# A change to a kernel

A Trainium2 kernel in raw Bass. Each change is traced through the code before it is run; then its result is given, and at the end why.

## The inputs

From the reference program:

~~~python
D_MODEL = 1024
BATCH = 1
SEQ = 512
DEPTH = 1
NSA_HEADS = 8
NSA_KV_GROUPS = 2
NSA_HEAD_DIM = 64
NSA_WIDTH = NSA_HEADS * NSA_HEAD_DIM
NSA_KV_WIDTH = NSA_KV_GROUPS * NSA_HEAD_DIM
CMP_LEN = 32
CMP_STRIDE = 16
CMP_HIDDEN = 256
SEL_BLOCK = 64
SEL_TOPN = 16
WINDOW = 512
Q_BLOCK = 128
ROPE_THETA = 500000.0
ROPE_DIM = NSA_HEAD_DIM // 4
RET_HEADS = 4
RET_QK_DIM = 128
RET_V_DIM = 256
RET_QK_WIDTH = RET_HEADS * RET_QK_DIM
RET_V_WIDTH = RET_HEADS * RET_V_DIM
RET_CHUNK = 128
RET_ROPE_BASE = 10000.0
RMS_EPS = 1e-6
GN_EPS = 1e-6
PROJ_SIZES = (
    NSA_WIDTH,
    NSA_KV_WIDTH,
    NSA_KV_WIDTH,
    NSA_KV_WIDTH,
    NSA_KV_WIDTH,
    NSA_KV_WIDTH,
    NSA_KV_WIDTH,
    NSA_HEADS * 3,
    NSA_WIDTH,
    RET_QK_WIDTH,
    RET_QK_WIDTH,
    RET_V_WIDTH,
    RET_V_WIDTH,
    D_MODEL,
    D_MODEL,
)
PROJ_TOTAL = sum(PROJ_SIZES)
D_MIX = 2 * D_MODEL
ATTN_WIDTH = D_MIX // 2
SB_HEAD_DIM = 64
SB_HEADS = ATTN_WIDTH // SB_HEAD_DIM
SB_BLOCK = 128
def setup_inputs(seed=0):
    out = dict(first_inputs(seed))
    for name, value in second_inputs(seed + 1).items():
        if name != "x":
            out[name + "_2"] = value
    return out
def setup_inputs(seed=0):
    import zlib
    import numpy as np
    out = dict(_drawn_inputs(seed))
    spreads = {}
    factors = {'b_nsa_gate': 7.661,
     'cmp_pe_k': 8.0,
     'cmp_pe_v': 8.0,
     'ffn1_pre_g_2': 5.284,
     'ffn1_post_g_2': 7.416,
     'mix_pre_g_2': 3.578,
     'conv_b_2': 4.508,
     'd_skip_2': 24.848,
     'ssd_norm_g_2': 6.818,
     'attn_norm_g_2': 7.096,
     'mix_post_g_2': 4.838,
     'xa_pre_g_2': 5.901,
     'mem_g_2': 3.881,
     'xa_post_g_2': 23.727,
     'ffn2_pre_g_2': 105.152,
     'ffn2_post_g_2': 198.532}
    for name, (base, spread) in spreads.items():
        noise = np.random.default_rng([zlib.crc32(name.encode()), seed]).standard_normal(out[name].shape)
        drawn = base * np.exp(spread * noise) if base else spread * noise
        out[name] = __import__('jax').numpy.asarray(drawn.astype(out[name].dtype))
    for name, factor in factors.items():
        out[name] = (out[name] * factor).astype(out[name].dtype)
    return out
~~~

## The kernel

This version passes the check below. Parts that the changes do not touch are left out, as marked.

~~~python
import itertools
from contextlib import ExitStack
import numpy as np
import concourse.bass as bass
from concourse import mybir
F32 = mybir.dt.float32
F32R = mybir.dt.float32r
ACT = mybir.ActivationFunctionType
ALU = mybir.AluOpType
AX = mybir.AxisListType.X
P = 128
S = 512
SC = S // P
# ... lines 14 to 21 left out
NSA_HEADS, NSA_GROUPS, DH = 8, 2, 64
NSA_PAIRS = NSA_HEADS // 2
NSA_SCALE = DH ** -0.5
# ... lines 25 to 27 left out
SB_PAIRS = 8
SSD_HEADS, SSD_P, SSD_N = 16, 64, 128
# ... lines 30 to 33 left out
XA_HEADS, XA_DH = 4, 256
# ... lines 35 to 40 left out
PARAMS = [("g_pre", DK), ("g_post", DK), ("g_ffn1_pre", DK), ("g_ffn1_post", DK), ("g_mix_pre", DK),
          ("g_attn", DK), ("g_ssd", DK), ("g_mix_post", DK), ("g_xa_pre", DK), ("g_mem", DK),
          ("g_xa_post", DK), ("g_ffn2_pre", DK), ("g_ffn2_post", DK), ("conv_b", CONV_TILES),
          ("conv_w", CONV_K * CONV_TILES), ("d_skip", DK), ("gate_b", 24), ("dt_b", SSD_HEADS),
          ("a_log", SSD_HEADS), ("pe_k", 32), ("pe_v", 32)]
# ... lines 46 to 51 left out
CONSTS = [("ident", P), ("ones", P), ("ones_ret", P), ("nsa_rot", P), ("causal", P), ("sb_mask", P),
          ("upper_incl", P), ("later", P), ("cmp_mask", SC * 32), ("cmp_keep", SC * 32)]
# ... lines 54 to 102 left out
OUT2 = [("a", m) for m in range(5)] + [("s", m) for m in range(5)] + [(half, m) for m in range(5, DK) for half in "as"]
BRANCH = {"out1": 0, "ffn1_down": 1, "out2": 2, "xa_o": 3, "ffn2_down": 4}
assert SLOT0["xa_v"] % 2 == 0 and HI_RING % 2 == 0 and RAW_RING % 2 == 0
ROWS = {n: j for j, n in enumerate(("pre", "post0", "post0_late", "pre0", "post1", "post1_late", "pre1", "attn", "ssd0",
# ... lines 107 to 125 left out
def tokens(h):
    return slice(h * HALF, (h + 1) * HALF)
def chunks(h):
    return slice(0, SC) if h is None else slice(h * SC // 2, (h + 1) * SC // 2)
def square_at(name, m, h):
    return m if h != 1 else DK + m - (DK - TAIL[name])
def wait_apart(eng, sem, value, seen):
    eng.wait_ge(sem, value)
    eng.sem_inc(seen, 1)
class Chain:
    def __init__(self, eng, sem):
        self.eng, self.sem, self.k = eng, sem, 0
# ... lines 138 to 141 left out
def block_program(nc, xT, mem_t, w_all, params, consts, rope, decay, w_gate, w_dt, w1k, w1v, w2k, w2v, out_t):
    ctx = ExitStack()
    with ctx:
        sems = {}
        def sem(name):
            if name not in sems:
                sems[name] = ctx.enter_context(nc.semaphore(name))
            return sems[name]
# ... lines 150 to 167 left out
        def place(name, shape, off, dt=F32):
            size = int(np.prod(shape[1:])) * 4
            assert arena0 + off * 1024 + size <= arena_end, (name, off, size, (arena_end - arena0) / 1024)
            return nc.alloc_sbuf_tensor_at(name, shape, dt, offset=arena0 + int(off * 1024))
# ... lines 172 to 174 left out
        def const(name):
            return CO[:, CCOL[name][0]:CCOL[name][1]]
        ACC = [ctx.enter_context(nc.psum_tensor(f"acc{b}", [P, S], F32)) for b in range(2)]
        PS = [ctx.enter_context(nc.psum_tensor(f"bank{b}", [P, S], F32)) for b in range(6)]
# ... lines 179 to 194 left out
        W2 = {"k": place("cmp_w2_k", [P, 2, DH], 101), "v": place("cmp_w2_v", [P, 2, DH], 101.5)}
        KCT = place("cmp_keys", [P, 2, 32], 112)
        VCT = place("cmp_values", [P, 2, DH], 112.25)
# ... lines 198 to 229 left out
        MGL = place("merged_lo", [P, 8, S], 32, F32R)
        MGH = place("merged_hi", [P, 8, S], 74, F32R)
        AH = place("ffn_hi", [P, FK, S], 32, F32R)
        AL = place("ffn_lo", [P, FK, S], 76, F32R)
        QKV = place("sb_qkv", [P, SB_RING * 3, S], 32)
        OSB = place("sb_out", [P, 8, S], 80)
        BVT = place("sb_v_tokens", [P, SC, P], 123)
        ATQ = place("sb_out_square", [P, S], 125)
        SBT = place("sb_weights_t", [P, 5, S], 104)
        SBV = place("sb_suffixed", [P, 3, S], 96)
        OSH = [place("sb_hi_a", [P, 2, S], 123, F32R), place("sb_hi_b", [P, 3, S], 56, F32R),
               place("sb_hi_c", [P, 4, S], 32, F32R)]
        OSL = place("sb_lo", [P, 8, S], 80, F32R)
        XB = place("ssd_xbc", [P, 8, S], 56)
        ZS = place("ssd_z", [P, 8, S], 32)
        XT = place("ssd_x_late", [P, 4, S], 72)
        BTK = place("ssd_b_tokens", [P, 2, SC, P], 96)
        CBM = place("ssd_cb", [P, 2, SC, P], 100)
# ... lines 248 to 254 stand in the diff
        WDR = place("dt_w_raw", [P, DK, SSD_HEADS], 111.5)
        WDH = place("dt_w_hi", [P, DK, SSD_HEADS], 112, F32R)
        WDL = place("dt_w_lo", [P, DK, SSD_HEADS], 112.5, F32R)
        DTX = place("dt_in", [P, SC, SSD_HEADS], 113.5)
        DTL = place("dt_log", [P, SC, SSD_HEADS], 113.75)
        DT = place("dt", [P, SC, SSD_HEADS], 114)
        ADT = place("a_dt", [P, SC, SSD_HEADS], 114.25)
        DEND = place("decay_to_end", [P, SC, SSD_HEADS], 114.5)
        CDEC = place("chunk_decay", [P, SC, SSD_HEADS], 114.75)
        EAL = place("a_exp", [P, SSD_HEADS], 113)
        YSH = [place("ssd_hi_a", [P, 4, S], 64, F32R), place("ssd_hi_b", [P, 4, S], 72, F32R)]
        YSL = [place("ssd_lo_a", [P, 4, S], 16, F32R), place("ssd_lo_b", [P, 4, S], 24, F32R)]
        XQ = place("xa_q", [P, 8, S], 32)
        XKT = place("xa_k", [P, 8, MEM], 48)
        MR = place("mem_raw", [P, DK, MEM], 48)
        MH = place("mem_hi", [P, DK, MEM], 96, F32R)
        ML = place("mem_lo", [P, DK, MEM], 104, F32R)
        MSQ = place("mem_square_sum", [P, MEM], 112)
# ... lines 273 to 278 left out
        CNM = place("xa_neg_max", [P, SC], 114.25)
        CSU = place("xa_sums", [P, SC], 114.5)
        CSR = place("xa_sum_recip", [P, SC], 114.75)
        ident, ones, ones_ret = const("ident"), const("ones"), const("ones_ret")
# ... lines 283 to 290 left out
        s_rsum, s_rroot = sem("row_summed"), sem("row_rooted")
# ... lines 292 to 313 left out
        def hidden_keys(b):
            return const("sb_mask").unsqueeze(1).broadcast_to([P, 1 if b < 2 else 2, P])
        def row_exp(n):
            return EV[:, n % 2, :]
# ... lines 318 to 340 left out
        def _(sp):
# ... lines 342 to 359 left out
            load_x(5, 6, 7)
            sp.dma_start(CO[:], consts).then_inc(s_in, 16)
            load_stage("nsa_rope", 3, 4)
            sp.dma_start(ROPE_N[:], rope[:, 0:2, :]).then_inc(s_in, 16)
            sp.dma_start(WGR[:], w_gate).then_inc(s_in, 16)
            load_stage("nsa_rope", 4)
            sp.dma_start(ROPE_R[:], rope[:, 2:4, :]).then_inc(s_late["rope_ret"], 16)
            load_stage("nsa_plain")
            for t in ("k", "v"):
                sp.dma_start(W1[t][:], w1k if t == "k" else w1v).then_inc(s_late["cmp_w"], 16)
                sp.dma_start(W2[t][:], w2k if t == "k" else w2v).then_inc(s_late["cmp_w"], 16)
            for name in ("ret_in", "z_ret", "z_nsa", "merge", "out1", "ffn1_up",
                         "ffn1_down", "sb_qkv", "sb_mix", "ssd_z", "out2", "xa_q", "xa_k", "xa_v", "xa_o", "ffn2_up",
                         "ffn2_down"):
                load_stage(name)
            for h in range(2):
                for k in range(DK):
                    sp.wait_ge(s_x, (8 + h) * DK + k + 1)
                    sp.dma_start(out_t[:, k, tokens(h)], X[:, k, tokens(h)]).then_inc(s_out, 16)
# ... lines 379 to 385 stand in the diff
                pool.wait_ge(sem("ret_decayed"), h * SC)
                pool.dma_start(RDEC[:], decay[:, h, :]).then_inc(s_late["decay"], 16)
            def residual_squares(b):
                for h in range(2):
                    for k in range(DK):
                        n, cols = (2 * b + h) * DK + k, tokens(h)
                        wait_apart(pool, s_asq, n + 1, sem("pool_seen"))
                        if k == 0:
                            nc.gpsimd.tensor_copy(SSQ[:, cols], SQB[:, 0, cols]).then_inc(s_aadd, 1)
                        else:
                            pool.wait_ge(s_aadd, n)
                            nc.gpsimd.tensor_tensor(SSQ[:, cols], SSQ[:, cols], SQB[:, k % 2, cols], ALU.add).then_inc(
                                s_aadd, 1)
            residual_squares(0)
            residual_squares(1)
            pool.dma_start(WDR[:], w_dt).then_inc(s_late["dt_w"], 16)
            def keep_later(view, op, blocks):
                return nc.gpsimd.affine_select(out=view, in_=view, compare_op=op, fill=0.0, base=0,
                                               pattern=[[0, blocks], [1, P]], channel_multiplier=-1)
            def attn_square(p):
                wait_apart(pool, sem("attn_squared"), p + 1, sem("pool_seen"))
                if p == 0:
                    nc.gpsimd.tensor_copy(SSQ[:], ATQ[:]).then_inc(sem("attn_added"), 1)
                else:
                    pool.wait_ge(sem("attn_added"), p)
# ... lines 411 to 423 stand in the diff
                    if n:
                        pool.wait_ge(s_rsum, ROWS["ssd0"] + 1)
                    nc.gpsimd.tensor_copy(SSQ[:], SQ[:, n % 2, :]).then_inc(s_yadd, 1)
# ... lines 427 to 442 stand in the diff
            pool.dma_start(MR[:], mem_t).then_inc(s_late["mem"], 16)
            for k in range(DK):
                wait_apart(pool, s_msq, k + 1, sem("pool_seen"))
                if k == 0:
                    nc.gpsimd.tensor_copy(MSQ[:], SQ[:, 0, 0:MEM]).then_inc(s_madd, 1)
                else:
                    pool.wait_ge(s_madd, k)
                    nc.gpsimd.tensor_tensor(MSQ[:], MSQ[:], SQ[:, k % 2, 0:MEM], ALU.add).then_inc(s_madd, 1)
            residual_squares(2)
            residual_squares(3)
        @block.scalar
        def _(act):
            A = nc.scalar.activation
            nc.scalar.sem_inc(sem("sb_out"), 1)
            def split_hi(c):
                nb = WIDTH[c]
                act.wait_ge(s_raw[c % RAW_RING], 16 * (c // RAW_RING + 1))
                if c >= HI_RING:
                    act.wait_ge(s_used, c - HI_RING + 1)
                A(WH[:, c % HI_RING, 0:nb * P], WR[:, c % RAW_RING, 0:nb * P], ACT.Copy).then_inc(s_hi, 1)
# ... lines 463 to 478 left out
            def product_hi(j, dst, n=S):
                act.wait_ge(s_pr, j + 1)
                A(dst, PR[:, j % 2, 0:n], ACT.Copy).then_inc(s_ph, 1)
# ... lines 482 to 484 left out
            def row_root(name, bank=5, dim=D, at=chunks(None)):
                act.wait_ge(s_rsum, ROWS[name] + 1)
                A(RQ[:, at], PS[bank][:, at], ACT.Sqrt, scale=1.0 / dim, bias=EPS).then_inc(s_rroot, 1)
            def squared(name, m, h=None):
                cols = slice(0, S) if h is None else tokens(h)
# ... lines 490 to 493 left out
            def gained(name, gain, m, h=None):
                cols = slice(0, S) if h is None else tokens(h)
                bank = acc_bank(name, m) if h is None else tail_bank(name, m, h)
                ins = A(FO[:, m, cols], bank[:, cols], ACT.Copy, scale=par(gain, m))
# ... lines 498 to 525 left out
            def boundary(b, name, gain, next_gain, following):
                slots = tail_slots(name)
                row_root(f"post{b}", at=chunks(0))
                for h in range(2):
                    for k in range(DK):
                        n, cols = (2 * b + h) * DK + k, tokens(h)
                        act.wait_ge(s_x, n + 1)
                        A(HH[:, k, cols], X[:, k, cols], ACT.Copy, scale=par(next_gain, k)).then_inc(s_bh, 1)
# ... lines 534 to 551 left out
                act.wait_ge(s_spread, ROWS[f"pre{b}"] + 1)
                A(RP[:], PS[3][:], ACT.Copy).then_inc(s_rp, 1)
            def plain(name, dst, n=S):
                stage(name, lambda t: A(dst[:, t, :], acc(name, t)[:, 0:n], ACT.Copy).then_inc(s_acc, 1))
            def start_hi(*ks):
                for k in ks:
                    act.wait_ge(s_xin[k], 16 if k else 32)
                    A(HH[:, k, :], X[:, k, :], ACT.Copy, scale=par("g_pre", k)).then_inc(s_bh, 1)
# ... lines 560 to 575 left out
            A(WGH[:], WGR[:], ACT.Copy).then_inc(sem("gate_w_hi"), 1)
            row_root("pre")
            def nsa_rope_tile(t):
# ... lines 579 to 581 left out
                A(ev("nsa_rope", t), acc("nsa_rope", t), ACT.Copy).then_inc(s_acc, 1)
# ... lines 583 to 586 left out
            act.wait_ge(s_spread, ROWS["pre"] + 1)
            A(RP[:], PS[4][:], ACT.Copy).then_inc(s_rp, 1)
# ... lines 589 to 595 left out
            A(IDR[:], ident, ACT.Copy)
            A(CAR[:], const("causal"), ACT.Copy)
            A(CMR[:], const("cmp_mask"), ACT.Copy).then_inc(sem("nsa_masks"), 1)
# ... lines 599 to 602 left out
            def ret_in_leaves(p, s):
# ... lines 604 to 609 left out
                A(dst, ACC[(TILE0["ret_in"] + s) % 2][:], ACT.Copy).then_inc(s_acc, 1)
            for p in range(NSA_PAIRS):
                for i in range(SC):
                    u, kw = p * SC + i, (i + 1) * P
                    act.wait_ge(sem("nsa_sel_max"), u + 1)
                    for hh in range(2):
                        A(PB[:, hh, 0:kw], PS[hh][:, 0:kw], ACT.Exp, bias=NM[:, 2 + hh:3 + hh], scale=NSA_SCALE,
                          accum_out=SU[:, 2 + hh:3 + hh])
                    act.wait_ge(sem("nsa_win_max"), u + 1)
                    for hh in range(2):
                        A(PB[:, 2 + hh, 0:kw], PS[2 + hh][:, 0:kw], ACT.Exp, bias=NM[:, 4 + hh:5 + hh], scale=NSA_SCALE,
                          accum_out=SU[:, 4 + hh:5 + hh])
                    for hh in range(2):
                        ins = A(PC[:, hh, 0:N_CMP], PS[4][:, 32 * hh:32 * hh + N_CMP], ACT.Exp, bias=NM[:, hh:hh + 1],
                                scale=NSA_SCALE)
                    ins.then_inc(sem("nsa_exp"), 1)
                    act.wait_ge(sem("nsa_sel_turned"), u + 1)
                    for hh in range(2):
                        ins = A(PTS[:, hh, 0:i + 1, :], PS[hh][:, 0:kw].rearrange("p (c t) -> p c t", t=P), ACT.Copy)
# ... lines 629 to 631 left out
                    elif p:
                        act.wait_ge(sem("nsa_pv"), p * SC)
                        A(OA[:, p - 1, :], PS[5][:], ACT.Copy).then_inc(sem("nsa_out"), 1)
# ... lines 635 to 637 left out
            A(OA[:, NSA_PAIRS - 1, :], PS[5][:], ACT.Copy).then_inc(sem("nsa_out"), 1)
            ret_in_leaves(NSA_PAIRS - 1, 3)
            act.wait_ge(sem("ret_roped"), 2 + 8)
            for h in range(RET_HEADS):
# ... lines 642 to 644 left out
                for e in range(2):
                    A(ORT[:, h * 2 + e, :], PS[3 + e][:], ACT.Copy).then_inc(sem("ret_out"), 1)
                split_hi(SLOT0["z_ret"] + 2 * h + AHEAD)
                act.wait_ge(sem("ret_var"), h + 1)
                A(TA[:], PS[1][:], ACT.Sqrt, bias=EPS).then_inc(sem("ret_root"), 1)
# ... lines 650 to 659 left out
            def merge_tile(t):
# ... lines 661 to 663 left out
                else:
                    act.wait_ge(s_acc, TILE0["merge"] + t)
                    A(ev("merge", t), acc("merge", t), ACT.Copy).then_inc(s_acc, 1)
# ... lines 667 to 677 left out
                        A(ev(up, t), ev(up, t), ACT.Silu).then_inc(sem("gate_made"), 1)
                stage(up, tile, 2, s_acc)
                branch(f"ffn{n}_down", f"g_ffn{n}_post")
            ffn(1)
            boundary(1, "ffn1_down", "g_ffn1_post", "g_mix_pre", "sb_qkv")
            base = SLOT0["sb_qkv"]
            for s in range(COUNT["sb_qkv"]):
                if s >= 2:
                    split_hi(base + s + AHEAD)
                if s == 3:
                    act.wait_ge(s_late["dt_w"], 16)
                    A(WDH[:], WDR[:], ACT.Copy).then_inc(sem("dt_w_hi"), 1)
                    A(EAL[:], par("a_log", 0, SSD_HEADS), ACT.Exp).then_inc(sem("a_exp"), 1)
                if s == 9:
                    act.wait_ge(sem("dt_in"), 1)
                    A(DTL[:], DTX[:], ACT.Abs).then_inc(sem("dt_log"), 1)
                    act.wait_ge(sem("dt_log"), 1)
                    A(DTL[:], DTL[:], ACT.Exp, scale=-1.0).then_inc(sem("dt_log"), 1)
                    act.wait_ge(sem("dt_log"), 2)
# ... lines 697 to 702 stand in the diff
                A(sb_tmp(b), PS[b][:], ACT.Abs).then_inc(sem("sb_log"), 1)
            def sb_neg_exp(p, b):
                act.wait_ge(sem("sb_log"), sb_step(p, "abs", b))
                A(sb_tmp(b), sb_tmp(b), ACT.Exp, scale=-1.0).then_inc(sem("sb_log"), 1)
            def sb_log(p, b):
                act.wait_ge(sem("sb_log"), sb_step(p, "exp", b))
                A(sb_tmp(b), sb_tmp(b), ACT.Ln, bias=1.0).then_inc(sem("sb_log"), 1)
            def sb_exp(p, b):
                if p == 0 and b == 0:
                    act.wait_ge(sem("sb_last_keys"), 1)
                act.wait_ge(sem("sb_scanned"), p * 5 + b + 1)
                A(sb_tmp(b), sb_suffixed(b), ACT.Exp, scale=-1.0).then_inc(sem("sb_exp"), 1)
            def sb_turned(p, b):
                act.wait_ge(sem("sb_turned"), p * 5 + b + 1)
                A(SBT[:, b, :], PS[b][:], ACT.Copy).then_inc(sem("sb_early_t"), 1)
            def out_square(p):
                if p:
                    act.wait_ge(sem("attn_added"), p)
                act.wait_ge(sem("sb_out"), p + 2)
# ... lines 722 to 729 left out
            def chain_to_log(p, slots):
                nonlocal nxt
                for what, b in SB_ORDER:
                    if (what, b) == ("log", 0) and p:
                        act.wait_ge(sem("sb_pv"), p)
                        A(OSB[:, p - 1, :], PS[5][:], ACT.Copy).then_inc(sem("sb_out"), 1)
# ... lines 736 to 744 left out
            for p in range(SB_PAIRS):
# ... lines 746 to 749 left out
                if p + 1 < SB_PAIRS:
# ... lines 751 to 755 left out
            act.wait_ge(sem("sb_pv"), SB_PAIRS)
            A(OSB[:, SB_PAIRS - 1, :], PS[5][:], ACT.Copy).then_inc(sem("sb_out"), 1)
            out_square(SB_PAIRS - 1)
            for t in range(4, CONV_TILES):
                conv_silu(t)
            for g in range(2):
                act.wait_ge(sem("ssd_bt"), g + 1)
                A(BTK[:, g], PS[3 + g][:].rearrange("p (c n) -> p c n", c=SC), ACT.Copy).then_inc(sem("ssd_b_tokens"), 1)
            def z_silu(t):
                act.wait_ge(s_acc, TILE0["ssd_z"] + t + 1)
                A(ZS[:, t, :], ZS[:, t, :], ACT.Silu).then_inc(sem("z_silu"), 1)
            z_silu(0)
            row_root("attn", 1)
            split_hi(nxt)
            nxt += 1
            act.wait_ge(s_spread, ROWS["attn"] + 1)
            A(ATTN_RS, PS[2][:], ACT.Copy).then_inc(sem("mixer_rstd"), 1)
            split_hi(nxt)
            nxt += 1
# ... lines 775 to 784 stand in the diff
                    act.wait_ge(s_yadd, n - 1)
                A(SQ[:, n % 2, :], ssd_x(n), ACT.Square).then_inc(s_ysq, 1)
# ... lines 787 to 792 stand in the diff
                    y_square(n - 1)
                if n == 5:
                    row_root("ssd0", 3, D // 2)
                if n == 6:
                    act.wait_ge(s_spread, ROWS["ssd0"] + 1)
                    A(SSD_RS, ACC[(TILE0["out2"] + 1) % 2][:], ACT.Copy).then_inc(sem("mixer_rstd"), 1)
                for name in MIXER.get(n, ()):
                    mixer_hi(name)
                split_hi(nxt)
                nxt += 1
                if n < 7:
                    decay_exps(n + 1)
                for u in {0: (1, 2), 2: (3, 4), 4: (5, 6), 5: (7,)}.get(n, ()):
                    z_silu(u)
            y_square(7)
            split_hi(nxt)
            row_root("ssd1", 1, D // 2)
            for name in MIXER[8]:
                mixer_hi(name)
# ... lines 812 to 831 left out
            for t in range(XA_K_TILES):
# ... lines 833 to 836 left out
                A(XKT[:, t, :], acc("xa_k", t)[:, 0:MEM], ACT.Copy).then_inc(s_acc, 1)
            def xa_exps(h):
                act.wait_ge(sem("xa_max"), h + 1)
                for i in range(SC):
                    A(CP[:, i, :], PS[1 + i // 2][:, (i % 2) * MEM:(i % 2 + 1) * MEM], ACT.Exp,
                      bias=CNM[:, i:i + 1], scale=XA_DH ** -0.5, accum_out=CSU[:, i:i + 1]).then_inc(sem("xa_exp"), 1)
            def xa_softmax(h):
# ... lines 844 to 847 left out
                A(CVT[:, h % 2], acc("xa_v", h)[:].rearrange("p (c f) -> p c f", c=2), ACT.Copy).then_inc(s_acc, 1)
                split_hi(c + 1 + AHEAD)
            def xa_head(h, more):
                for mc in range(2):
                    act.wait_ge(sem("xa_turned"), h * 2 + mc + 1)
                    A(CPT[:, mc, :], PS[3 + mc][:], ACT.Copy).then_inc(sem("xa_probs_t"), 1)
# ... lines 854 to 868 left out
        def _(dve):
# ... lines 870 to 872 left out
            V.sem_inc(s_fsq, EV_RING)
            V.sem_inc(sem("ret_roped"), 2)
            V.sem_inc(sem("conv_sum"), 2)
            V.sem_inc(sem("ssd_done"), 1)
# ... lines 877 to 911 left out
            def row_rstd(name, at=chunks(None)):
                dve.wait_ge(s_rroot, ROWS[name] + 1)
                V.reciprocal(RC[:, at], RQ[:, at]).then_inc(s_rcol, 1)
            def add_square(name, m, h=None):
                n, cols = SQUARES0[name] + square_at(name, m, h), slice(0, S) if h is None else tokens(h)
# ... lines 917 to 935 left out
            def boundary(b, name, factor, gain=None, following=None):
# ... lines 937 to 958 left out
                def late_spread():
                    dve.wait_ge(s_spread, ROWS[f"post{b}_late"] + 1)
                row_rstd(f"post{b}", chunks(0))
                dve.wait_ge(s_spread, ROWS[f"post{b}"] + 1)
# ... lines 963 to 1048 left out
            def blocks(t, src):
                for g in range(2):
                    kv = src[64 * g:64 * g + 64, :].rearrange("p (m b r) -> p m b r", b=8, r=2)
                    for r in range(2):
                        for a in range(2):
                            pe_at = PCOL["pe_" + t][0] + r * 16 + a * 8
                            last = TT(BLK[t][64 * r:64 * r + 64, 8 * a:8 * a + 8, g * N_CMP:(g + 1) * N_CMP],
                                      kv[:, a:a + N_CMP, :, r].rearrange("p m b -> p b m"),
                                      PA[64 * g:64 * g + 64, pe_at:pe_at + 8].unsqueeze(2).broadcast_to(
# ... lines 1058 to 1080 left out
            TT(GT[:], PS[2][:, 0:SC * 24].rearrange("p (c h) -> p c h", c=SC),
               par("gate_b", 0, 24).unsqueeze(1).broadcast_to([P, SC, 24]), ALU.add).then_inc(sem("gate_sum"), 1)
# ... lines 1083 to 1087 left out
            for g in range(2):
                V.tensor_copy(KCT[DH * g:DH * (g + 1), g, 0:N_CMP], PS[2][DH * g:DH * (g + 1), 0:N_CMP])
# ... lines 1090 to 1107 left out
            for p in range(NSA_PAIRS):
                for i in range(SC):
# ... lines 1110 to 1127 left out
                    keep = const("cmp_keep")[:, i * 32:i * 32 + N_CMP].unsqueeze(1).broadcast_to([P, 2, N_CMP])
# ... lines 1129 to 1139 left out
                    TT(pc, pc, SW[:, 0:2].unsqueeze(2).broadcast_to([P, 2, N_CMP]), ALU.mult).then_inc(
# ... lines 1141 to 1150 left out
            def centre_values(h):
# ... lines 1152 to 1156 left out
                for e in range(2):
                    STT(out=RVT[:, :, e * P:(e + 1) * P], in0=RMS[:].unsqueeze(2).broadcast_to([P, SC, P]),
# ... lines 1159 to 1235 left out
            def qkv_scaled(acc, kind, dst):
                if kind == "q":
                    ins = STT(out=dst, in0=acc, scalar=DH ** -0.5, in1=RP[:], op0=ALU.mult, op1=ALU.mult)
# ... lines 1239 to 1242 left out
            for s in range(COUNT["sb_qkv"]):
# ... lines 1244 to 1250 left out
                if s == 6:
                    dve.wait_ge(sem("dt_rows"), 1)
                    TT(NROWS[0:SSD_HEADS, :], PS[2][0:SSD_HEADS, :], RP[0:SSD_HEADS, :], ALU.mult).then_inc(
                        sem("dt_rows_copied"), 1)
                if s == 8:
                    dve.wait_ge(sem("dt_psum"), 1)
                    TT(DTX[:], PS[4][:, 0:SC * SSD_HEADS].rearrange("p (c h) -> p c h", c=SC),
                       par("dt_b", 0, SSD_HEADS).unsqueeze(1).broadcast_to([P, SC, SSD_HEADS]), ALU.add).then_inc(
                        sem("dt_in"), 1)
                if s == 10:
# ... lines 1261 to 1263 left out
                    STT(out=ADT[:], in0=DT[:], scalar=-1.0, in1=EAL[:].unsqueeze(1).broadcast_to([P, SC, SSD_HEADS]),
# ... lines 1265 to 1296 left out
            def sb_scan(p, b):
                dve.wait_ge(sem("sb_log_beta"), p * 5 + b + 1)
                for _, i, at in parts_of(b):
                    end, stop = at + (i + 1) * P - 1, at - 1 if at else None
                    below = slice(end - 1, stop, -1)
# ... lines 1302 to 1339 left out
            for p in range(SB_PAIRS):
# ... lines 1341 to 1363 left out
            def by_head(t, n, c0, c1, width):
                return t[:, c0:c1, 2 * n:2 * n + 2].unsqueeze(3).broadcast_to([P, c1 - c0, 2, width])
            def ssd_final(n):
# ... lines 1367 to 1369 left out
                dve.wait_ge(sem("ssd_row_exp"), n + 1)
                chain.link(TT(TB[:, P:S], row_exp(n)[:, P:S], PS[4][:, P:S], ALU.mult))
# ... lines 1372 to 1387 left out
            for n in range(8):
# ... lines 1389 to 1391 left out
                chain.link(TT(X1[:], PS[0][:].rearrange("p (c h d) -> p c h d", c=SC, h=2), by_head(DT, n, 0, SC, SSD_P),
                              ALU.mult))
                TT(X2[:], X1[:], by_head(DEND, n, 0, SC, SSD_P), ALU.mult).then_inc(sem("ssd_x12"), 1)
                for hh in range(2):
                    dve.wait_ge(sem("ssd_seg_exp"), n * 2 + hh + 1)
                    TT(LM[:, hh], LM[:, hh], CBM[:, n // 4], ALU.mult).then_inc(sem("ssd_m"), 1)
                if n == 1:
                    dve.wait_ge(sem("mixer_rstd"), 1)
                if n == 5:
                    row_rstd("ssd0")
# ... lines 1402 to 1408 left out
                for c in (1, 2):
                    for hh in range(2):
                        cols, h = slice(DH * hh, DH * (hh + 1)), 2 * n + hh
                        ins = STT(out=STT_[:, c, cols], in0=STT_[:, c - 1, cols], scalar=CDEC[:, c, h:h + 1],
                                  in1=PS[4][:, c * P + DH * hh:c * P + DH * (hh + 1)], op0=ALU.mult, op1=ALU.add)
# ... lines 1414 to 1426 left out
            dve.wait_ge(s_spread, ROWS["ssd1"] + 1)
# ... lines 1428 to 1430 left out
            def mem_steps(s):
                if s == 9:
                    row_rstd("mem", chunks(0))
                if s == 11:
                    dve.wait_ge(s_spread, ROWS["mem"] + 1)
# ... lines 1436 to 1445 left out
            def xa_softmax(h):
# ... lines 1447 to 1454 left out
                TT(CP[:], CP[:], CSR[:].unsqueeze(2).broadcast_to([P, SC, MEM]), ALU.mult).then_inc(sem("xa_scaled"), 1)
# ... lines 1456 to 1473 left out
        def _(pe):
            MM, TR = nc.tensor.matmul, nc.tensor.transpose
            def gemm(name, s, hi, lo, k0=0, n=S, made=None, half=None, ks=None, h=None):
# ... lines 1477 to 1481 left out
                tile, cols = TILE0[name] + t, slice(0, n) if h is None else tokens(h)
                bank = acc_bank(name, t) if h is None or name not in BRANCH else tail_bank(name, t, h)
                if half is not None:
                    ks = range(half * nb // 2, (half + 1) * nb // 2)
# ... lines 1486 to 1497 left out
                for k in ks:
# ... lines 1499 to 1502 left out
                    for r, (w, at, a) in enumerate(parts):
                        x = sb_hi(k)[:, cols] if a is OSH else a[:, k0 + k, cols]
                        ins = MM(bank[:, cols], w[:, at, k * P:(k + 1) * P], x,
# ... lines 1506 to 1513 left out
            def row_sums(name, bank=5, at=chunks(None), parts=(SSQ[:],)):
                for c in range(at.start, at.stop):
                    for j, part in enumerate(parts):
                        ins = MM(PS[bank][:, c:c + 1], part[:, c * P:(c + 1) * P], ones[:, 0:1], start=j == 0,
                                 stop=j == len(parts) - 1)
                ins.then_inc(s_rsum, 1)
            def row_spread(name, bank, at=chunks(None)):
                pe.wait_ge(s_rcol, ROWS[name] + 1)
                for c in range(at.start, at.stop):
                    ins = MM(bank[:, c * P:(c + 1) * P], RC[:, c:c + 1].broadcast_to([P, P]), ident, start=True, stop=True)
# ... lines 1524 to 1527 left out
            def tail(b, name, slot):
# ... lines 1529 to 1531 left out
                slot(slots[0], h=1, half=0)
                post_sums(b, name, 0)
                slot(slots[0], h=1, half=1)
# ... lines 1535 to 1537 left out
            def after_boundary(b, branch, name, between=None):
# ... lines 1539 to 1554 left out
                gemm(name, TOGETHER, HH, HL, half=0, h=1)
                row_spread(f"pre{b}", PS[3])
                gemm(name, TOGETHER, HH, HL, half=1, h=1)
# ... lines 1558 to 1563 left out
            def narrow_rows(bank, w_hi, w_lo, cols):
                for k in range(DK):
                    for r, (w, a) in enumerate(((w_hi, HH), (w_hi, HL), (w_lo, HH))):
                        ins = MM(PS[bank][0:cols, :], w[:, k, :], a[:, k, :], start=r == 0 and k == 0,
# ... lines 1568 to 1585 left out
            gemm("nsa_rope", TOGETHER, HH, HL, half=0)
            row_spread("pre", PS[4])
            gemm("nsa_rope", TOGETHER, HH, HL, half=1)
            def half_turn(t):
# ... lines 1590 to 1592 left out
                MM(PS[2 + t % 2][:], const("nsa_rot"), EV[:, (EV0["nsa_rope"] + t) % EV_RING, :], start=True,
# ... lines 1594 to 1611 left out
            for n, t in enumerate(("k", "v")):
# ... lines 1613 to 1616 left out
                for j in range(2):
                    for b in range(16):
                        ins = MM(PS[n][:, j * 2 * N_CMP:(j + 1) * 2 * N_CMP], W1[t][:, b, j * P:(j + 1) * P],
# ... lines 1620 to 1623 left out
            for g in range(2):
                for j in range(2):
                    MM(PS[2][DH * g:DH * (g + 1), 0:N_CMP], W2["k"][:, j, :], HG["k"][:, j, g * N_CMP:(g + 1) * N_CMP],
                       start=j == 0, stop=j == 1)
            for g in range(2):
                for j in range(2):
                    ins = MM(PS[2][0:N_CMP, P + DH * g:P + DH * (g + 1)], HG["v"][:, j, g * N_CMP:(g + 1) * N_CMP],
# ... lines 1631 to 1636 left out
            head_rows = (slice(0, DH), slice(DH, 2 * DH))
            def wide_scores(p, i, branch):
                kw = (i + 1) * P
                for hh, rows in enumerate(head_rows):
                    MM(PS[2 * branch + hh][:, 0:kw], QK[rows, p, i * P:(i + 1) * P], QK[rows, 5 + branch, 0:kw], start=True,
                       stop=False)
                for hh in range(2):
                    ins = MM(PS[2 * branch + hh][:, i * P:kw], IDR[:], CAR[:], start=False, stop=True)
                return ins
            def cmp_scores(p, i):
                MM(PS[4][:, 0:64], IDR[:], CMR[:, i * 32:(i + 1) * 32].unsqueeze(1).broadcast_to([P, 2, 32]), start=True,
                   stop=False)
                return MM(PS[4][:, 0:64], QK[:, p, i * P:(i + 1) * P], KCT[:].rearrange("p g c -> p (g c)"), start=False,
# ... lines 1650 to 1658 left out
            for p in range(NSA_PAIRS):
                for i in range(SC):
                    u, cols = p * SC + i, slice(i * P, (i + 1) * P)
# ... lines 1662 to 1679 left out
                    for c in range(i + 1):
                        for hh, rows in enumerate(head_rows):
                            MM(PS[5][rows, cols], VS[:, c, rows], PTS[:, hh, c, :], start=c == 0, stop=False)
                    for c in range(i + 1):
                        for hh, rows in enumerate(head_rows):
                            MM(PS[5][rows, cols], VW[:, c, rows], PTW[:, hh, c, :], start=False, stop=False)
                    for hh, rows in enumerate(head_rows):
                        ins = MM(PS[5][rows, cols], VCT[0:N_CMP, hh, :], PTC[0:N_CMP, hh, :], start=False, stop=True)
# ... lines 1688 to 1695 left out
            for h in range(RET_HEADS):
                if h:
                    pe.wait_ge(sem("ret_root"), h)
                for j in range(SC):
                    if j == 2:
                        pe.wait_ge(sem("ret_v_tokens"), h * 2 + 2)
                    MM(ret_score_bank(j)[:, 0:S - j * P], RQK[:, h + RET_HEADS, j * P:(j + 1) * P], RQK[:, h, j * P:S], start=True,
# ... lines 1703 to 1705 left out
                for j in range(SC):
                    pe.wait_ge(sem("ret_decayed"), h * SC + j + 1)
                    for e in range(2):
                        ins = MM(PS[3 + e][:, j * P:S], RVT[:, j, e * P:(e + 1) * P], RSM[:, j, 0:S - j * P],
# ... lines 1710 to 1715 left out
                for e in range(2):
                    ins = MM(PS[1][:], ones_ret, EV[:, 2 + e, :], start=e == 0, stop=e == 1)
# ... lines 1718 to 1729 left out
                out1(s)
            tail(0, "out1", out1)
            def ffn(n, entered, left, branch):
                after_boundary(entered, branch, f"ffn{n}_up")
                down = f"ffn{n}_down"
                def slot(s, **how):
                    gemm(down, s, AH, AL, (s % 3) * SLOT_K, made=PROD0[f"ffn{n}"], **how)
                for s in range(tail_slots(down)[0]):
                    slot(s)
                tail(left, down, slot)
            ffn(1, 0, 1, "out1")
            def dt_steps(s):
                if s == 6:
                    pe.wait_ge(sem("dt_w_lo"), 1)
                    narrow_rows(2, WDH, WDL, SSD_HEADS).then_inc(sem("dt_rows"), 1)
                if s == 7:
                    pe.wait_ge(sem("dt_rows_copied"), 1)
                    token_major(4, SSD_HEADS).then_inc(sem("dt_psum"), 1)
# ... lines 1748 to 1753 stand in the diff
            def mixed(names):
                for name in names:
                    gemm("sb_mix", MIX_AT[name], HH, HL)
            def qkv_ready(p, kinds):
                if p >= SB_RING:
                    pe.wait_ge(s_acc, TILE0["sb_mix"] + max(MIX_AT[f"{kind}{p}"] for kind in kinds) + 1)
            def scored(b, parts, p):
                for hh, i, at in parts:
                    rows = slice(DH * hh, DH * (hh + 1))
                    ins = MM(PS[b][:, at:at + (i + 1) * P], qkv("q", p)[rows, i * P:(i + 1) * P], qkv("k", p)[rows, 0:(i + 1) * P],
                             start=at == 0, stop=True, skip_group_check=True)
                return ins
            def long_blocks(p):
                for b in range(2):
                    scored(b, parts_of(b), p).then_inc(sem("sb_scored"), 1)
            def middle_blocks(p):
                for j in range(2):
                    for b in (2, 3):
# ... lines 1772 to 1785 left out
            def values(i, banks):
                for j in range(i + 1):
                    for hh in range(2):
                        b, at = [(b, at) for b in banks for h, blk, at in parts_of(b) if (h, blk) == (hh, i)][0]
                        rows = slice(DH * hh, DH * (hh + 1))
                        ins = MM(PS[5][rows, i * P:(i + 1) * P], BVT[:, j, rows], SBT[:, b, at + j * P:at + (j + 1) * P],
# ... lines 1792 to 1798 left out
            pe.wait_ge(sem("dt_decays"), 1)
# ... lines 1800 to 1805 left out
            for p in range(SB_PAIRS):
                more = p + 1 < SB_PAIRS
# ... lines 1808 to 1823 left out
                values(1, (4,)).then_inc(sem("sb_pv"), 1)
                if more:
                    last_block(p + 1, False)
                    mixed(MIX_TURNS[p][0:2])
                    qkv_ready(p + 1, "v")
                    v_turn(p + 1)
                    mixed(MIX_TURNS[p][2:])
            gemm("ssd_z", 0, HH, HL)
            pe.wait_ge(sem("conv_silu"), 4)
            for g in range(2):
                turn(3 + g, XB[:, 2 * g, :], SC).then_inc(sem("ssd_bt"), 1)
            pe.wait_ge(sem("sb_out"), SB_PAIRS + 1)
            for g in range(2):
                for c in range(SC):
                    cols = slice(c * P, (c + 1) * P)
                    ins = MM(PS[(5, 0)[g]][:, cols], XB[:, 2 * g, cols], XB[:, 2 * g + 1, cols], start=True, stop=True)
                ins.then_inc(sem("ssd_cb_psum"), 1)
            pe.wait_ge(sem("attn_added"), SB_PAIRS)
            row_sums("attn", 1)
            gemm("ssd_z", 1, HH, HL, half=0)
            row_spread("attn", PS[2])
# ... lines 1845 to 1866 stand in the diff
            pe.wait_ge(sem("mixer_rstd"), 1)
            decay_sums(0)
            pe.wait_ge(sem("ssd_cb"), 2)
            turn_x(0)
            for n in range(8):
                g = n // 4
                if n < 6:
# ... lines 1874 to 1880 stand in the diff
                    pe.wait_ge(s_acc, TILE0["out2"])
                    row_spread("ssd0", ACC[(TILE0["out2"] + 1) % 2])
                    gemm("out2", 0, OSH, OSL, half=1)
                if n == 7:
                    pe.wait_ge(sem("mixer_rstd"), 2)
                    gemm("out2", 1, OSH, OSL)
                pe.wait_ge(sem("ssd_x12"), n + 1)
                pe.wait_ge(sem("ssd_done"), n + 1)
                for c in range(SC - 1):
                    ins = MM(PS[4][:, c * P:(c + 1) * P], BTK[:, g, c, :], X2[:, c].rearrange("p h d -> p (h d)"),
                             start=True, stop=True)
                ins.then_inc(sem("ssd_new"), 1)
                pe.wait_ge(sem("ssd_m"), n * 2 + 2)
                for c in range(SC):
                    for hh in range(2):
                        MM(PS[5][DH * hh:DH * (hh + 1), c * P:(c + 1) * P], X1[:, c, hh, :], LM[:, hh, c, :],
                           start=True, stop=True)
                pe.wait_ge(sem("ssd_states"), n + 1)
                for c in range(1, SC):
                    ins = MM(PS[4][:, c * P:(c + 1) * P], STT_[:, c - 1, :], XB[:, 2 * g + 1, c * P:(c + 1) * P],
# ... lines 1901 to 1905 left out
            pe.wait_ge(sem("ssd_row_exp"), 8)
# ... lines 1907 to 1914 left out
            def out2(s, half=None, **how):
                if OUT2[s][0] == "a":
                    gemm("out2", s, OSH, OSL, half=half, **how)
# ... lines 1918 to 1932 left out
            def xa_scores(h):
                pe.wait_ge(s_acc, TILE0["xa_k"] + 2 * h + 2)
                for i in range(SC):
                    for e in range(2):
                        ins = MM(PS[1 + i // 2][:, (i % 2) * MEM:(i % 2 + 1) * MEM], XQ[:, h * 2 + e, i * P:(i + 1) * P],
                                 XKT[:, h * 2 + e, :], start=e == 0, stop=e == 1)
                ins.then_inc(sem("xa_scored"), 1)
            def xa_values(h):
# ... lines 1941 to 1943 left out
                for mc in range(2):
                    out = acc_bank("xa_v", h)[:, mc * XA_DH:(mc + 1) * XA_DH].rearrange("p (e f) -> p e f", e=2)
                    for k in range(DK):
                        for r, (w, at, m) in enumerate(((WH, c % HI_RING, MH), (WL, c % RAW_RING, MH), (WH, c % HI_RING, ML))):
                            ins = MM(out, m[:, k, mc * P:(mc + 1) * P], w[:, at:at + 2, k * P:(k + 1) * P],
                                     start=r == 0 and k == 0, stop=r == 2 and k == DK - 1)
                ins.then_inc(s_used, 2)
            def xa_head(h, more):
# ... lines 1952 to 1964 left out
                for e in range(2):
                    for mc in range(2):
                        ins = MM(PS[(5, 0)[e]][:], CVT[:, h % 2, mc, e * P:(e + 1) * P], CPT[:, mc, :], start=mc == 0,
# ... lines 1968 to 1985 left out
def shape_constants():
    k, m = np.arange(P)[:, None], np.arange(P)[None, :]
    rot = np.zeros((P, P))
    for d in range(P):
        if d % DH < 8:
            rot[d + 8, d] = 1
        elif d % DH < 16:
# ... lines 1993 to 1995 left out
    parts = {"ident": np.eye(P), "ones": np.ones((P, P)), "ones_ret": np.full((P, P), 1.0 / RET_DV), "nsa_rot": rot,
             "causal": np.where(m > k, NEG, 0.0), "sb_mask": np.where(m >= k, SB_NEG, 0.0),
             "upper_incl": 1.0 * (k <= m), "later": 1.0 * (k > m),
# ... lines 1999 to 2004 left out
    for d in range(P):
        if d % DH < 16:
            ang = pos * inv[d % 8]
            rope[d, 0] = np.cos(ang)
            rope[d, 1] = np.sin(ang) * (-1 if d % DH < 8 else 1)
# ... lines 2010 to 2025 left out
def stream(w_in, w_nsa_o, w_ret_o, w_out, ffn, w_in2, w_out2, wq, wkv, wo, pairs):
# ... lines 2027 to 2046 left out
    out += [flat(halves[half][:, m]) for half, m in OUT2]
# ... lines 2048 to 2052 left out
def kernel(x, norm_pre, w_in, b_nsa_gate, cmp_pe_k, cmp_w1_k, cmp_w2_k, cmp_pe_v, cmp_w1_v, cmp_w2_v, w_nsa_o,
# ... lines 2054 to 2060 left out
    pairs = np.concatenate([np.arange(DH) + DH * h for p in range(NSA_PAIRS) for h in (p, p + NSA_PAIRS)])
    def spread(v):
        return np.broadcast_to(v.reshape(1, -1), (P, v.size))
    def positions(pe):
        v = pe.reshape(16, 2, DH).transpose(2, 1, 0).reshape(DH, 32)
        return np.concatenate([v, v], axis=0)
    def hidden(w1):
        return w1.reshape(16, 2, DH, CMP_HIDDEN).transpose(1, 2, 0, 3).reshape(P, 16, CMP_HIDDEN)
    conv_w = a["conv_w_2"][0]
    values = {
# ... lines 2071 to 2078 left out
        "d_skip": columns(np.repeat(a["d_skip_2"][0], SSD_P)), "gate_b": spread(a["b_nsa_gate"]),
# ... lines 2080 to 2084 left out
    data = {
# ... lines 2086 to 2092 left out
        "w_gate": narrow(a["w_in"][:, 1280:1304]), "w_dt": narrow(w2in[:, -SSD_HEADS:]),
        "w1k": hidden(a["cmp_w1_k"]), "w1v": hidden(a["cmp_w1_v"]),
        "w2k": a["cmp_w2_k"].reshape(2, P, DH).transpose(1, 0, 2),
        "w2v": a["cmp_w2_v"].reshape(2, P, DH).transpose(1, 0, 2),
# ... lines 2097 to 2108 left out
~~~

## The check

Each version is built for the chip and then run in the instruction-level simulator with its race detector on. The run must end, and the outputs must be finite and agree with the reference within bounds. A version can fail by a data race, a semaphore race, a deadlock, NaN or inf, wrong values, a read of memory that it has not written, or a refusal by the build. The simulator fills memory that was never written with NaN and refuses most reads of bytes that still belong to an earlier tile.

## Change 1, to the kernel above

~~~diff
--- before.py
+++ after.py
@@ -248,7 +248,7 @@
         NROWS = EV[:, 3, :]
         X1 = place("ssd_x_dt", [P, SC, 2, SSD_P], 48)
         X2 = place("ssd_x_decayed", [P, SC, 2, SSD_P], 50)
-        LSG = place("ssd_segments", [P, SC, 2, P], 52)
+        ACS = place("a_dt_sums", [P, SC, SSD_HEADS], 113.25)
         LM = place("ssd_decays", [P, 2, SC, P], 104)
         ATTN_RS, SSD_RS = EV[:, 2, :], EV[:, 3, :]
         STT_ = place("ssd_states", [P, 3, P], 110)
@@ -379,7 +379,6 @@
             sp.wait_ge(s_out, 32 * DK)
         @block.gpsimd
         def _(pool):
-            nc.gpsimd.sem_inc(sem("ssd_rows"), 1)
             pool.wait_ge(sem("nsa_out"), NSA_PAIRS)
             pool.dma_start(RDEC[:], decay[:, 0, :]).then_inc(s_late["decay"], 16)
             for h in range(1, RET_HEADS):
@@ -411,13 +410,6 @@
                     nc.gpsimd.tensor_tensor(SSQ[:], SSQ[:], ATQ[:], ALU.add).then_inc(sem("attn_added"), 1)
             for p in range(SB_PAIRS - 1):
                 attn_square(p)
-            def segments(n):
-                heads = slice(n * 2, n * 2 + 2)
-                wait_apart(pool, sem("ssd_rows"), n + 1, sem("pool_seen"))
-                for c in range(SC):
-                    nc.gpsimd.tensor_tensor(LSG[:, c], const("later").unsqueeze(1).broadcast_to([P, 2, P]),
-                                            ADT[:, c, heads].unsqueeze(2).broadcast_to([P, 2, P]), ALU.mult).then_inc(
-                        sem("ssd_lhs"), 1)
             def ssd_square(n):
                 wait_apart(pool, s_ysq, n + 1, sem("pool_seen"))
                 if n % 4 == 0:
@@ -427,16 +419,12 @@
                 else:
                     pool.wait_ge(s_yadd, n)
                     nc.gpsimd.tensor_tensor(SSQ[:], SSQ[:], SQ[:, n % 2, :], ALU.add).then_inc(s_yadd, 1)
-            pool.wait_ge(sem("sb_pv"), SB_PAIRS)
-            segments(0)
             attn_square(SB_PAIRS - 1)
             for g in range(2):
                 pool.wait_ge(sem("ssd_cb"), g + 1)
                 keep_later(CBM[:, g], ALU.is_ge, SC).then_inc(sem("ssd_cb_masked"), 1)
             pool.wait_ge(s_rsum, ROWS["attn"] + 1)
             for n in range(8):
-                if n < 7:
-                    segments(n + 1)
                 if n:
                     ssd_square(n - 1)
             pool.wait_ge(sem("ssd_y"), 8)
@@ -697,6 +685,7 @@
                     A(DTL[:], DTL[:], ACT.Ln, bias=1.0).then_inc(sem("dt_log"), 1)
             act.wait_ge(sem("dt_sums"), 1)
             A(DEND[:], PS[5][:, 0:64].rearrange("p (c h) -> p c h", c=SC), ACT.Exp)
+            A(ACS[:], PS[5][:, 128:192].rearrange("p (c h) -> p c h", c=SC), ACT.Copy)
             A(CDEC[:], PS[5][:, 64:128].rearrange("p (c h) -> p c h", c=SC), ACT.Exp).then_inc(sem("dt_decays"), 1)
             def sb_abs(p, b):
                 act.wait_ge(sem("sb_scored"), p * 5 + b + 1)
@@ -775,10 +764,18 @@
             def decay_exps(n):
                 act.wait_ge(sem("ssd_seg"), n + 1)
                 for hh in range(2):
-                    A(LM[:, hh], PS[1 + hh][:].rearrange("p (c t) -> p c t", c=SC), ACT.Exp).then_inc(sem("ssd_seg_exp"), 1)
-                act.wait_ge(sem("ssd_rows"), n + 2)
+                    for c in range(SC):
+                        ins = A(LM[:, hh, c, :], PS[1 + hh][:, c * P:(c + 1) * P], ACT.Relu, scale=-1.0,
+                                bias=ACS[:, c, 2 * n + hh:2 * n + hh + 1])
+                    ins.then_inc(sem("ssd_fall"), 1)
+                for hh in range(2):
+                    act.wait_ge(sem("ssd_fall"), 2 * n + hh + 1)
+                    A(LM[:, hh], LM[:, hh], ACT.Exp, scale=-1.0).then_inc(sem("ssd_seg_exp"), 1)
                 act.wait_ge(sem("ssd_done"), max(n, 1))
-                A(row_exp(n)[:, P:S], PS[3][:, P:S], ACT.Exp).then_inc(sem("ssd_row_exp"), 1)
+                for hh in range(2):
+                    half = slice(DH * hh, DH * (hh + 1))
+                    ins = A(row_exp(n)[half, P:S], PS[1 + hh][half, P:S], ACT.Exp)
+                ins.then_inc(sem("ssd_row_exp"), 1)
             def y_square(n):
                 act.wait_ge(sem("ssd_done"), n + 2)
                 if n >= 2:
@@ -787,6 +784,7 @@
             def mixer_hi(name):
                 k = int(name[1])
                 product_hi(PROD0["mixer"] + MIXER_AT[name], sb_hi(k) if name[0] == "a" else YSH[k // 4][:, k % 4, :])
+            act.wait_ge(sem("dt_decays"), 1)
             decay_exps(0)
             for n in range(8):
                 if n:
@@ -1748,6 +1746,7 @@
                 if s == 11:
                     pe.wait_ge(sem("adt"), 1)
                     MM(PS[5][:, 0:64], const("later"), ADT[:].rearrange("p c h -> p (c h)"), start=True, stop=True)
+                    MM(PS[5][:, 128:192], const("upper_incl"), ADT[:].rearrange("p c h -> p (c h)"), start=True, stop=True)
                     MM(PS[5][:, 64:128], ones, ADT[:].rearrange("p c h -> p (c h)"), start=True, stop=True).then_inc(
                         sem("dt_sums"), 1)
             after_boundary(1, "ffn1_down", "sb_qkv", dt_steps)
@@ -1845,22 +1844,14 @@
             gemm("ssd_z", 1, HH, HL, half=1)
             pe.wait_ge(sem("ssd_b_tokens"), 2)
             def decay_sums(n):
+                if n:
+                    pe.wait_ge(sem("ssd_row_exp"), n)
                 for hh in range(2):
                     for c in range(SC):
-                        if hh == 0:
-                            pe.wait_ge(sem("ssd_lhs"), n * SC + c + 1)
-                        ins = MM(PS[1 + hh][:, c * P:(c + 1) * P], LSG[:, c, hh, :], const("upper_incl"), start=True, stop=True)
+                        ins = MM(PS[1 + hh][:, c * P:(c + 1) * P],
+                                 ADT[:, c, 2 * n + hh:2 * n + hh + 1].broadcast_to([P, P]), const("upper_incl"),
+                                 start=True, stop=True)
                 ins.then_inc(sem("ssd_seg"), 1)
-                if n:
-                    pe.wait_ge(sem("ssd_row_exp"), n)
-                if n == 6:
-                    pe.wait_ge(s_rroot, ROWS["ssd0"] + 1)
-                for c in range(1, SC):
-                    for hh in range(2):
-                        h = 2 * n + hh
-                        ins = MM(PS[3][DH * hh:DH * (hh + 1), c * P:(c + 1) * P],
-                                 ADT[:, c, h:h + 1].broadcast_to([P, SSD_P]), const("upper_incl"), start=True, stop=True)
-                ins.then_inc(sem("ssd_rows"), 1)
             def turn_x(n):
                 pe.wait_ge(sem("conv_silu"), CONV_TILES)
                 turn(0, ssd_x(n), SC).then_inc(sem("ssd_x_turned"), 1)
@@ -1874,7 +1865,6 @@
                     gemm("ssd_z", n + 2, HH, HL)
                 if n == 5:
                     pe.wait_ge(s_yadd, 4)
-                    pe.wait_ge(sem("ssd_row_exp"), n + 1)
                     row_sums("ssd0", 3)
                 if n == 6:
                     gemm("out2", 0, OSH, OSL, half=0)
~~~

### Trace

1. The hunks, in order.
 - Placements: `LSG` (52) goes. `ACS` comes, `[P, SC, SSD_HEADS]` fp32 at 113.25.
 - Pool start: the first `sem_inc` of `ssd_rows` goes.
 - Pool: `segments` and its calls go, with the `sb_pv` wait and the `ssd_lhs` increments.
 - Act: a Copy of `PS[5][:, 128:192]` into `ACS`.
 - Act `decay_exps`: Relu from `PS[1+hh]` with bias `ACS` into `LM`, semaphore `ssd_fall`, in-place Exp, and `row_exp` read from halves of `PS[1+hh]`.
 - Act: a wait on `dt_decays` before `decay_exps(0)`.
 - PE `dt_steps`: an `upper_incl` matmul into `PS[5][:, 128:192]`.
 - PE `decay_sums`: broadcast `ADT` stationary, the `ssd_row_exp` wait moved to the front, the `PS[3]` matmuls and the `s_rroot` wait dropped.
 - PE at n == 5: the `ssd_row_exp` wait goes.

2. Is the algebra right? `"upper_incl": 1.0 * (k <= m)` as stationary gives out[m, col] = sum over k <= m of `ADT`, so `ACS` is cum(m) on partition m. In `decay_sums` the stationary operand is `ADT[:, c, h]` broadcast over 128 columns, so `PS[1+hh][m, t]` = cum(t) for every m. The Relu gives max(0, cum(m) - cum(t)). `ADT` is -DT times exp(a_log), so it is not positive, and for t >= m this is the nonnegative fall. Exp with scale -1 gives exp(cum(t) - cum(m)), the old value. For t < m both forms give exp(0) = 1, and `keep_later` masks `CBM` there. The algebra closes.

3. Are the rows right? The old `PS[3]` rows 0-63 held cum(t) of head 2n and rows 64-127 that of head 2n+1. The new reads are `PS[1][0:64, P:S]` and `PS[2][64:128, P:S]`, the same heads on the same partitions. Closed.

4. The three matmuls into `PS[5]` at s == 11 use columns 0:64, 128:192 and 64:128, each with `start=True, stop=True`. The Trainium skill's PSUM page says that the first-matmul flag clears bits and not data, and none of the three accumulates, so all keep their data. The `dt_sums` increment sits on the last. The skill's TensorE page states that matmuls complete in program order, so Act's wait covers all three.

5. PE overwriting `PS[1]` and `PS[2]`: can `decay_sums(1)` write before Act has read head pair 0? `pe.wait_ge(sem("ssd_row_exp"), n)` with n = 1 needs the increment on Act's last read of pair 0, and Act is a strict FIFO. With n = 7 it needs 7, which comes from `decay_exps(6)`. For n = 0, `pe.wait_ge(sem("mixer_rstd"), 1)` follows the reads of `PS[1]` by `row_root("attn", 1)` and of `PS[2]` for `ATTN_RS`. Closed.

6. Does that earlier wait make a cycle? `row_exp(n)` needs `ssd_seg` n+1 and `ssd_done` max(n, 1). It never needs `ssd_seg` n+2. The old routine held the same wait later in the same call, and only matmuls moved behind it. No new cycle.

7. `PS[3]` at n == 5: `decay_sums` no longer writes its rows there. The last earlier reader is the `BTK` copy of g = 0, covered by `pe.wait_ge(sem("ssd_b_tokens"), 2)`. `row_root("ssd0", 3, ...)` reads it alone, so both dropped waits lost their purpose.

8. `ssd_fall` for n = 0 gets 1 and 2, and the Exps wait for 1 and 2. For n = 3 the values are 7 and 8, for n = 7 they are 15 and 16. Only Act increments it, in order, and the last of four Relus carries each increment, so the in-place Exp has its data. No printed waiter of `ssd_rows` or `ssd_lhs` remains; left-out lines cannot be checked.

9. Pool: `attn_square(7)` waits on `attn_squared` 8 itself, `keep_later` on `ssd_cb`, and `ssd_square(n-1)` on `s_ysq` n. The removed `sb_pv` wait protected `LSG`, which is gone. The `MR` DMA still stands after `pool.wait_ge(sem("ssd_y"), 8)`.

10. Operands: a Relu bias of shape [P, 1] in SBUF with a PSUM source is an ordinary activation form. The broadcast stationary operand resembles `RC[:, c:c + 1].broadcast_to([P, P])`, which has the same shape and fp32 type. Legal.

11. Whose bytes does `ACS` occupy? Its size is 4 x 16 x 4 = 256 bytes, so 113.25 to 113.5. `EAL` is 64 bytes at 113, `WDL` ends at 113 and `DTX` begins at 113.5. Against those direct neighbours it fits exactly.

12. Is any larger buffer over that span while `ACS` is live? `ACS` is written after `dt_sums`, before the stick-breaking loop, and is read in `decay_exps(0)` to `(7)`, after that loop. In between, `SBT = place("sb_weights_t", [P, 5, S], 104)` is in use. Its size is 5 x 512 x 4 = 10240 bytes, 10 KiB, so it spans 104 to 114. Plane 4 spans 112 to 114 and covers all of `ACS`: 113.25 is float 320 of that plane, 113.5 is float 384.

13. Is plane 4 really written? `V.tensor_copy(SBT[:, b, :], PS[b][:])` in Vector's `sb_turned(p, b)`, called for b = 2 to 4, writes all 512 columns, and the count `p * 5 + b + 1` runs over five b per pair. `values(1, (4,))` on PE reads `SBT[:, 4, ...]` for every pair. So plane 4 is written in each of eight pairs, the last time for p = 7.

14. Do the other small tiles show the boundary? `DTX` (113.5), `DTL` (113.75), `EAL` (113) and the dt weights lie below 114, and their printed uses end in the qkv stage. `DT` (114), `ADT` (114.25), `DEND` (114.5) and `CDEC` (114.75) must survive the loop and start at 114 or above. `ACS` needs the same lifetime but sits below 114. The added wait on `dt_decays` orders only the first write, and nothing printed rewrites `ACS` after the loop.

15. What does Act then read? The bias `ACS[:, c, 2n+hh]` is a turned attention weight of pair 7, a finite value. The Relu becomes max(0, w - cum(t)), so the decay is about exp(cum(t) - w) and not exp(cum(t) - cum(m)). Keys late in a chunk lose their +cum(m) term and are damped far too much. The within-chunk SSD output is wrong for all sixteen heads and reaches the mixer output. Exp of a nonpositive argument stays at or below 1, so nothing becomes inf or NaN.

16. Could it be reported as another kind first? The clobbering copy is Vector's and the Relu is Act's; PE waits for the copy on `sb_late_t` before `values(1, (4,))` raises `sb_pv`, and Act waits for `sb_pv` 8 before `decay_exps(0)`, so the accesses are ordered and no race arises. The bytes have been written, so no never-written NaN is met. Both tensors are placed at explicit offsets, as `OSB` and `OSL` are, both at 80; an overlap is not refused by the printed `place`, which asserts only the arena's end.

17. Weighing: the algebra, banks, semaphores and Pool order hold. The one fault is the life of `ACS` under `SBT` plane 4, certain on every schedule. The forecast is a run that ends with finite outputs that differ from the reference.

Verdict before the run: it gives wrong values (chance of passing: 4 in 100).

### Result

The version read memory that it had not written, or went out of bounds.

~~~text
RuntimeError: Attempt to read data for sbuf tensor a_dt_sums_125 (id: 93) accessed memory that's potentially conflicting with
  - sb_weights_t_112 (line 171, 
~~~

## Trying a fix

Steps 12 to 14 found it: the refused read is `a_dt_sums`, the conflicting tensor is `sb_weights_t`; the message is cut after line 171. `ACS` needs bytes free from its first write to its last Relu, so it is best made after the loop, in the freed span at 52.

~~~diff
--- before.py
+++ after.py
@@ -249,5 +249,5 @@
         X1 = place("ssd_x_dt", [P, SC, 2, SSD_P], 48)
         X2 = place("ssd_x_decayed", [P, SC, 2, SSD_P], 50)
-        ACS = place("a_dt_sums", [P, SC, SSD_HEADS], 113.25)
+        ACS = place("a_dt_sums", [P, SC, SSD_HEADS], 52)
         LM = place("ssd_decays", [P, 2, SC, P], 104)
         ATTN_RS, SSD_RS = EV[:, 2, :], EV[:, 3, :]
@@ -686,5 +686,4 @@
             act.wait_ge(sem("dt_sums"), 1)
             A(DEND[:], PS[5][:, 0:64].rearrange("p (c h) -> p c h", c=SC), ACT.Exp)
-            A(ACS[:], PS[5][:, 128:192].rearrange("p (c h) -> p c h", c=SC), ACT.Copy)
             A(CDEC[:], PS[5][:, 64:128].rearrange("p (c h) -> p c h", c=SC), ACT.Exp).then_inc(sem("dt_decays"), 1)
             def sb_abs(p, b):
@@ -785,5 +784,7 @@
                 k = int(name[1])
                 product_hi(PROD0["mixer"] + MIXER_AT[name], sb_hi(k) if name[0] == "a" else YSH[k // 4][:, k % 4, :])
-            act.wait_ge(sem("dt_decays"), 1)
+            act.wait_ge(sem("dt_sums"), 2)
+            A(ACS[:], PS[3][:, 0:64].rearrange("p (c h) -> p c h", c=SC), ACT.Copy).then_inc(sem("dt_decays"), 1)
+            act.wait_ge(sem("dt_decays"), 2)
             decay_exps(0)
             for n in range(8):
@@ -1747,5 +1748,4 @@
                     pe.wait_ge(sem("adt"), 1)
                     MM(PS[5][:, 0:64], const("later"), ADT[:].rearrange("p c h -> p (c h)"), start=True, stop=True)
-                    MM(PS[5][:, 128:192], const("upper_incl"), ADT[:].rearrange("p c h -> p (c h)"), start=True, stop=True)
                     MM(PS[5][:, 64:128], ones, ADT[:].rearrange("p c h -> p (c h)"), start=True, stop=True).then_inc(
                         sem("dt_sums"), 1)
@@ -1844,4 +1844,6 @@
             gemm("ssd_z", 1, HH, HL, half=1)
             pe.wait_ge(sem("ssd_b_tokens"), 2)
+            MM(PS[3][:, 0:64], const("upper_incl"), ADT[:].rearrange("p c h -> p (c h)"), start=True, stop=True).then_inc(
+                sem("dt_sums"), 1)
             def decay_sums(n):
                 if n:
~~~

`ADT` survives the loop, and `PS[3]` is free once `ssd_b_tokens` is 2. `ACS` takes bytes that `LSG` held until now, written after the last `sb_pv`. `dt_sums` 2 and `dt_decays` 2 order the product, the copy and the first Relu; the second increments follow the first ones. The `PS[3]` row sums at n == 5 come after `ssd_row_exp` 1. The remaining risk is a left-out reader or a second fault behind the first; passing is likely. Chance of passing: 85 in 100.

The patched version passed the check.

The run confirms that `ACS` at 52, filled after the loop, is neither overwritten nor refused; the patched version was not run on a chip. The patch cures the fault. It gives up forming the sums beside the other two products of `dt_steps`, for one more PE-to-Act handoff, whose waits no run tested alone. "takes bytes that `LSG` held until now" is false of the failing version: change 1 had already removed `LSG`.

## Why change 1 failed

The deciding rule is in the section on the check, read with the message: most reads are refused when their bytes belong to another tensor. Before the change nothing of this kind had to outlive the stick-breaking loop below 114: `LSG` was filled only behind `pool.wait_ge(sem("sb_pv"), SB_PAIRS)`. The refused read is likely the first Relu of `decay_exps(0)`.

By the code, a chip would be harmed too: the bias would be attention weights in place of decay sums, giving wrong SSD output (not run).

The trace in hindsight. The cause was found in steps 11 to 14, and the arithmetic there holds. Step 16 drew the wrong kind of failure from it. It says "The bytes have been written, so no never-written NaN is met" and rests on `place` asserting only the arena's end. That covers half of the checker's rule. The check also "refuses most reads of bytes that still belong to an earlier tile", and ownership goes by tensor, so most reads under one name of bytes last written under another are refused, as this one was. Shared offsets such as 80 for `sb_out` and `sb_lo` pass the build, but they do not show that a tensor may be read after another one has written its bytes. Steps 12 and 13 already held the writer, the reader and the overlap, so the refusal followed before any value could be compared. Step 15's wrong decays describe what a chip would compute (not run), and step 17's "a run that ends with finite outputs" fell with step 16. The patched version passed with the algebra of step 2 kept, which supports the step's reading of it.

To carry over. When a change places a new long-lived buffer at a fixed offset in a shared arena, add up the byte span of every tensor written between its write and its last read. If one of them has written bytes that the buffer's later read takes, this simulator refuses most such reads by tensor name before any output can be compared.
